# A change to a kernel

A Trainium2 kernel in Tile for eight cores. Each change is traced through the code before it is run; then its result is given, and at the end why.

## The inputs

From the reference program:

~~~python
D_MODEL = 2048
BATCH = 1
SEQ = 256
DEPTH = 1
CHUNK = 64
H_A = 8
DK_A = 128
DV_A = 128
D_A = H_A * DK_A
H_B = 8
DH_B = 128
D_B = H_B * DH_B
N_PAST_CHUNKS = 8
BAND = N_PAST_CHUNKS + 1
REL_FUTURE = CHUNK - 1
REL_PAST = 2 * CHUNK - 1
N_REL = REL_FUTURE + REL_PAST + 1
D_FF = -(-8 * D_MODEL // (3 * 256)) * 256
N_IN = 4 * D_A + 3 * D_B + 2 * D_MODEL
EPS = 1e-6
kernel_name = "hybrid_hgrn2_chunkattn_gated_block"
_drawn_inputs = setup_float32
def setup_float32(seed: int = 0) -> dict:
    key = jax.random.key(0)
    ks = jax.random.split(key, 16)
    f32 = jnp.float32
    def nrm(k, shape, scale):
        return jax.random.normal(k, shape, f32) * scale
    return {
        "x": nrm(ks[0], (BATCH, SEQ, D_MODEL), 1.0),
        "w_in": nrm(ks[1], (DEPTH, D_MODEL, N_IN), D_MODEL ** -0.5),
        "b_gate": nrm(ks[2], (DEPTH, 2 * D_MODEL), 0.02),
        "norm_mix": 1.0 + nrm(ks[3], (DEPTH, D_MODEL), 0.02),
        "norm_ffn": 1.0 + nrm(ks[4], (DEPTH, D_MODEL), 0.02),
        "hgrn_lb_logits": nrm(ks[5], (DEPTH + 1, D_A), 0.5),
        "hgrn_out_gain": 1.0 + nrm(ks[6], (DEPTH, D_A), 0.02),
        "q_gain": 1.0 + nrm(ks[7], (DEPTH, DH_B), 0.02),
        "k_gain": 1.0 + nrm(ks[8], (DEPTH, DH_B), 0.02),
        "rel_bias": nrm(ks[9], (DEPTH, H_B, N_REL), 0.1),
        "w_proj_a": nrm(ks[10], (DEPTH, D_A, D_MODEL), D_A ** -0.5),
        "w_proj_b": nrm(ks[11], (DEPTH, D_B, D_MODEL), D_B ** -0.5),
        "w_out": nrm(ks[12], (DEPTH, D_MODEL, D_MODEL), D_MODEL ** -0.5),
        "w_ffn_in": nrm(ks[13], (DEPTH, D_MODEL, 2 * D_FF), D_MODEL ** -0.5),
        "w_ffn_out": nrm(ks[14], (DEPTH, D_FF, D_MODEL), D_FF ** -0.5),
    }
def setup_float32(seed=0):
    import zlib
    import numpy as np
    out = dict(_drawn_inputs(seed))
    spreads = {}
    factors = {'b_gate': 8.0,
     'norm_mix': 5.508,
     'norm_ffn': 16.623,
     'hgrn_lb_logits': 2.881,
     'hgrn_out_gain': 7.943,
     'q_gain': 8.0,
     'k_gain': 8.0,
     'rel_bias': 24.472}
    for name, (base, spread) in spreads.items():
        noise = np.random.default_rng([zlib.crc32(name.encode()), seed]).standard_normal(out[name].shape)
        drawn = base * np.exp(spread * noise) if base else spread * noise
        out[name] = __import__('jax').numpy.asarray(drawn.astype(out[name].dtype))
    for name, factor in factors.items():
        out[name] = (out[name] * factor).astype(out[name].dtype)
    return out
def setup_inputs():
    return {k: jnp.asarray(v).astype(jnp.bfloat16) for k, v in setup_float32(0).items()}
~~~

## The kernel

This version passes the check below.

~~~python
import numpy as np
import ml_dtypes
from concourse import bass, mybir
ACT = mybir.ActivationFunctionType
OP = mybir.AluOpType
BF = mybir.dt.bfloat16
F32 = mybir.dt.float32
I32 = mybir.dt.int32
AX = mybir.AxisListType
GROUPS = [list(range(8))]
EIGHT = ("core_a", "core_b", "hbm")
EPS = 1e-6
D = 2048
KT = 16
FH = 704
SYNC = mybir.DependencyInfo(mybir.DependencyClass.Sync, mybir.DependencyReason.DATA)
LEVELS = (128, 64, 32, 16, 8, 4, 2, 1)
C_ID, C_J, C_MASK, C_BLK = 0, 128, 256, 448
def input_shard_spec():
    return {
        "norm_ffn": (None, EIGHT),
        "hgrn_lb_logits": (None, EIGHT),
        "hgrn_out_gain": (None, EIGHT),
        "rel_bias": (None, EIGHT, None),
        "w_proj_a": (None, None, EIGHT),
        "w_proj_b": (None, None, EIGHT),
        "w_out": (None, None, EIGHT),
        "w_ffn_out": (None, None, EIGHT),
    }
def _constants():
    c = np.zeros((128, 576), np.float32)
    c[:, C_ID : C_ID + 128] = np.eye(128)
    c[:, C_J : C_J + 128] = np.eye(128)[::-1]
    s = (np.arange(128) % 32)[:, None]
    t = np.arange(32)[None, :]
    for j, b in enumerate((16, 8, 4, 2, 1)):
        ok = (s // (2 * b) == t // (2 * b)) & (s % (2 * b) < b) & (t % (2 * b) >= b)
        c[:, C_MASK + 32 * j : C_MASK + 32 * j + 32] = ok
    c[:, C_MASK + 160 : C_MASK + 192] = s == t
    c[:, C_BLK : C_BLK + 128] = (np.arange(128)[:, None] // 32) == (np.arange(128)[None, :] // 32)
    return c.astype(ml_dtypes.bfloat16)
def kernel(tc, ins, outs):
    nc = tc.nc
    V, S, P, T, Q = nc.vector, nc.scalar, nc.gpsimd, nc.tensor, nc.sync
    out = outs[0]
    consts = nc.inline_tensor(_constants(), name="consts_tab")
    relx = nc.dram_tensor("relx", [384], BF)
    with (
        tc.sbuf_pool(name="sb", bufs=1) as sb,
        tc.psum_pool(name="psA", bufs=4) as psA,
        tc.psum_pool(name="psB", bufs=4) as psB,
        tc.manual_schedule(engines={mybir.EngineType.PE, mybir.EngineType.SP, mybir.EngineType.DVE, mybir.EngineType.Activation, mybir.EngineType.Pool}),
    ):
        def bank(pool=psA):
            return pool.tile([128, 512], F32, name="bank", tag="bank")
        def bankb():
            return bank(psB)
        def tl(shape, dt, name, tag=None):
            return sb.tile(shape, dt, name=name, tag=tag or name)
        cst = tl([128, 576], BF, "cst")
        zid = tl([128, 384], BF, "zid")
        ones = tl([128, 1], BF, "ones")
        ident = cst[:, C_ID : C_ID + 128]
        anti = cst[:, C_J : C_J + 128]
        mask = cst[:, C_MASK : C_MASK + 192]
        blk = cst[:, C_BLK : C_BLK + 128]
        w_fq = tl([128, KT, 256], BF, "w_fq", "s_fq")
        w_qk = tl([128, KT, 256], BF, "w_qk", "s_b")
        w_v = tl([128, 8, 256], BF, "w_v")
        w_ig = tl([128, KT, 256], BF, "w_ig", "s_ig")
        w_g = tl([128, KT, 512], BF, "w_g", "s_g")
        w_pa = tl([128, 8, 256], BF, "w_pa")
        w_pb = tl([128, 8, 256], BF, "w_pb")
        w_o = tl([128, KT, 256], BF, "w_o")
        w_fhi = tl([128, KT, 2, 320], BF, "w_fhi")
        w_half = tl([128, KT, 2, 64], BF, "w_half", "s_half")
        w_flo = tl([128, KT, 2, 384], BF, "w_flo")
        x_own = tl([128, 2, 256], BF, "x_own")
        x_sb = tl([128, 2, D], BF, "x_sb", "s_x")
        hT = tl([128, KT, 256], BF, "hT", "s_h")
        rmix = tl([16, 128], BF, "rmix")
        rows = tl([16, 128], BF, "rows")
        gmix = tl([128, 16], F32, "gmix")
        cols = tl([128, 16], F32, "cols")
        onesf = tl([128, 256], F32, "onesf")
        mhalf = tl([128, 4], F32, "mhalf")
        V.memset(rows[:], 0.0)
        V.memset(mhalf[:], -0.5)
        V.memset(onesf[:], 1.0)
        V.memset(ones[:], 1.0)
        V.memset(zid[:], 0.0)
        def rpow(dst, src):
            P.tensor_tensor(dst, src, mhalf[:, 0 : src.shape[-1]], OP.pow)
        snd = [[tl([128, 8, 128], BF, f"snd{i}{h}") for h in range(2)] for i in range(3)]
        for h in range(2):
            V.memset(snd[0][h][:], 0.0)
        order = []
        depth = [4]
        def load(dst, src, after=None):
            n = depth[0]
            i = Q.dma_start(out=dst, in_=src).ins
            for dep in ([order[-n].name] if len(order) >= n else []) + ([after.name] if after else []):
                tc.add_manual_dep(i, dep, SYNC, reason="load order")
            order.append(i)
            return i
        xv = ins["x"][0].rearrange("(h p) d -> p h d", p=128)
        for c in range(4):
            load(x_sb[:, :, 512 * c : 512 * c + 512], xv[:, :, 512 * c : 512 * c + 512])
            if c == 0:
                Q.dma_start(out=cst[:, 0:128], in_=consts[:, 0:128])
                Q.dma_start(out=rmix[:], in_=ins["norm_mix"][0, :].rearrange("(k p) -> k p", p=128))
        tc.keep_in_program_order(S.preload_act_table_set("natural_log_exp_and_others"))
        P.dma_start(out=rows[6:8], in_=ins["hgrn_lb_logits"][:, :])
        P.dma_start(out=rows[8:9], in_=ins["q_gain"][:, :])
        P.dma_start(out=rows[9:10], in_=ins["k_gain"][:, :])
        P.dma_start(out=rows[0:2], in_=ins["norm_ffn"][0, :].rearrange("(k p) -> k p", p=128))
        pid_q = nc.sync.partition_id()
        pid_p = nc.gpsimd.partition_id()
        pid_s = nc.scalar.partition_id()
        pid_v = nc.vector.partition_id()
        pid_t = nc.tensor.partition_id()
        rel_row = tl([1, 384], BF, "rel_row")
        gain_bc = tl([128, 128], BF, "gain_bc")
        for j in range(2):
            P.dma_start(
                out=rows[2 + 2 * j : 4 + 2 * j],
                in_=ins["b_gate"][0, bass.ds(pid_p * 256 + D * j, 256)].rearrange("(k p) -> k p", p=128),
            )
        P.dma_start(out=rel_row[:, 64:255], in_=ins["rel_bias"][0, :, :])
        P.dma_start(out=cst[:, 128:576], in_=consts[:, 128:576])
        P.dma_start(out=gain_bc[:], in_=ins["hgrn_out_gain"][0, :].partition_broadcast(128))
        wi = ins["w_in"][0].rearrange("(k p) n -> p k n", p=128)
        def load_pair(dst, ks, col, after=None):
            for k in ks:
                load(dst[:, k : k + 4], wi[:, k : k + 4, bass.ds(pid_q * 256 + col, 256)], after)
                after = None
        def load_gates(j, ks, after=None):
            for k in ks:
                load(
                    w_g[:, k : k + 4, 256 * j : 256 * j + 256],
                    wi[:, k : k + 4, bass.ds(pid_q * 256 + 7168 + D * j, 256)],
                    after,
                )
                after = None
        K4 = range(0, KT, 4)
        load_pair(w_fq, K4, 0)
        load_pair(w_qk, K4, 4096)
        load_pair(w_ig, K4[:2], 2048)
        for h in range(2):
            P.memset(snd[1][h][:], 0.0)
        def load_proj():
            for w, nm in ((w_pb, "w_proj_b"), (w_pa, "w_proj_a")):
                for k in range(0, 8, 4):
                    load(w[:, k : k + 4], ins[nm][0].rearrange("(k p) n -> p k n", p=128)[:, k : k + 4])
        def load_out(ks, after=None):
            for k in ks:
                load(w_o[:, k : k + 4], ins["w_out"][0].rearrange("(k p) n -> p k n", p=128)[:, k : k + 4], after)
                after = None
        wf = ins["w_ffn_in"][0].rearrange("(r e p) n -> p e r n", e=2, p=128)
        def load_ffn(hi, ks, after):
            t, c0, w = (w_fhi, 384, 320) if hi else (w_flo, 0, 384)
            n = ks.step
            for k in ks:
                for u in range(2):
                    load(t[:, k : k + n, u], wf[:, k // 8, k % 8 : k % 8 + n, bass.ds(pid_q * FH + 5632 * u + c0, w)], after)
                    after = None
        def warm(n):
            p = bank()
            for _ in range(n):
                T.matmul(p[:, 0:384], zid[:, 0:128], zid[:], start=True, stop=True)
        warm(3)
        pc = bankb()
        T.matmul(pc[:, 0:16], rmix[:], ident[0:16, 0:16], start=True, stop=True)
        V.tensor_copy(gmix[:], pc[:, 0:16])
        ss8 = tl([128, 2, 5], F32, "ss8")
        V.memset(ss8[:, :, 4:5], EPS)
        ss = tl([128, 2], F32, "ss")
        rstd = tl([128, 2], F32, "rstd")
        junk = tl([128, D], BF, "junk", "s_E")
        diag = tl([128, 256], F32, "diag")
        R = tl([128, 256], F32, "R")
        hbg = tl([128, 4], F32, "hbg")
        lb = tl([128, 8], F32, "lb")
        qk = tl([128, 1], F32, "qk")
        G = tl([128, 256], BF, "G")
        c1, lc2 = lb[:, 1:2], lb[:, 3:4]
        pqk = [bank() for _ in range(2)]
        def project_qk(ks):
            for k in ks:
                for h in range(2):
                    T.matmul(pqk[h][:, 0:256], hT[:, k, 128 * h : 128 * h + 128], w_qk[:, k], start=k == 0, stop=k == KT - 1)
        for c in range(4):
            for h in range(2):
                S.activation(junk[:, 512 * c : 512 * c + 512], x_sb[:, h, 512 * c : 512 * c + 512], ACT.Square, scale=D**-0.5, accum_out=ss8[:, h, c : c + 1])
        def transpose(c):
            if c == 3:
                V.reduce_sum(ss[:], ss8[:], axis=AX.X)
                rpow(rstd[:], ss[:])
            for h in range(2):
                pt = bankb()
                for j in range(4):
                    k = 4 * c + j
                    T.matmul(pt[:, 128 * j : 128 * j + 128], x_sb[:, h, 128 * k : 128 * k + 128], ident, start=True, stop=True)
                hs = slice(128 * h, 128 * h + 128)
                V.tensor_tensor(
                    hT[:, 4 * c : 4 * c + 4, hs],
                    pt[:].rearrange("p (k t) -> p k t", k=4),
                    gmix[:, 4 * c : 4 * c + 4].unsqueeze(2).to_broadcast([128, 4, 128]),
                    OP.mult,
                )
        def project_f(ks):
            for k in ks:
                for a in range(2):
                    T.matmul(pf[a][:, 0:256], w_fq[:, k, 128 * a : 128 * a + 128], hT[:, k], start=k == 0, stop=k == KT - 1)
        pf = [bank() for _ in range(2)]
        transpose(0)
        warm(2)
        transpose(1)
        warm(2)
        project_f(range(0, 4))
        transpose(2)
        project_f(range(4, 8))
        transpose(3)
        project_f(range(8, 12))
        T.matmul(pc[:, 16:32], rows[:], ident[0:16, 0:16], start=True, stop=True)
        project_f(range(12, KT))
        for h in range(2):
            V.tensor_scalar(diag[:, 128 * h : 128 * h + 128], ident, rstd[:, h : h + 1], None, OP.mult)
        P.tensor_copy(x_own[:], x_sb[:, :, bass.ds(pid_p * 256, 256)])
        for h in range(2):
            P.memset(snd[2][h][:], 0.0)
        trow = tl([1, 128], BF, "trow")
        srow = tl([1, 128], BF, "srow")
        def misc():
            V.tensor_copy(zid[:, 128:256], ident)
            V.memset(trow[:], 0.0)
            V.memset(srow[:], 0.0)
            V.memset(trow[:, 0:64], 1.0)
            V.memset(srow[:, 64:128], -1e30)
            V.tensor_copy(rel_row[:, 0:64], rel_row[:, 64:65].to_broadcast([1, 64]))
            V.tensor_copy(rel_row[:, 255:384], rel_row[:, 254:255].to_broadcast([1, 129]))
            P.dma_start(out=relx[:].rearrange("(o n) -> o n", o=1), in_=rel_row[:])
        def tables():
            V.tensor_copy(cols[:], pc[:, 16:32])
            V.tensor_tensor(lb[:, 0:1], cols[:, 7:8], cols[:, 6:7], OP.subtract)
            S.activation(lb[:, 0:1], lb[:, 0:1], ACT.Exp)
            V.tensor_tensor(qk[:], cols[:, 8:9], cols[:, 9:10], OP.mult)
            V.tensor_scalar(hbg[:], cols[:, 2:6], 0.5, None, OP.mult)
            V.tensor_scalar(lb[:, 0:1], lb[:, 0:1], 1.0, None, OP.add)
            V.tensor_scalar(qk[:], qk[:], 128.0**0.5, None, OP.mult)
            V.reciprocal(lb[:, 1:2], lb[:, 0:1])
            V.tensor_scalar(lb[:, 2:3], lb[:, 1:2], -1.0, 1.0, OP.mult, OP.add)
            V.tensor_scalar(lb[:, 2:3], lb[:, 2:3], 1e-30, None, OP.max)
        def scale_rows():
            pR = bankb()
            for h in range(2):
                w = slice(128 * h, 128 * h + 128)
                T.matmul(pR[:, w], onesf[:, 0:128], diag[:, w], start=True, stop=True)
            S.copy(R[:], pR[:, 0:256])
        x_in = tl([128, 2, 256], F32, "x_in")
        e_in = tl([128, 2, 256], F32, "e_in")
        l_in = tl([128, 2, 256], F32, "l_in")
        lf = tl([128, 256], F32, "lf")
        b = tl([128, 256], F32, "b")
        k_ = tl([128, 256], BF, "k_")
        q_ = tl([128, 256], BF, "q_")
        d = tl([128, 8, 256], F32, "d", "s_x")
        E_ = tl([128, 8, 256], BF, "E", "s_E")
        qke = tl([128, 16, 256], BF, "qke", "s_qk")
        qe, ke = qke[:, 0:8], qke[:, 8:16]
        natB = tl([128, 2, 256], BF, "natB")
        natI = tl([128, 2, 256], BF, "natI")
        natV = tl([128, 256], BF, "natV")
        def sides(ap, B):
            v = ap.rearrange("p (n w) -> p n w", w=2 * B)
            return v[:, :, 0:B], v[:, :, B : 2 * B]
        def level_diff(ls, p1, p2):
            for l in ls:
                B = LEVELS[l]
                bl, br = sides(b[:], B)
                dl, dr = sides(d[:, l], B)
                mid = bl[:, :, B - 1 : B].to_broadcast([128, 128 // B, B])
                (P if B in p1 else V).tensor_tensor(dl, mid, bl, OP.subtract)
                (P if B in p2 else V).tensor_tensor(dr, br, mid, OP.subtract)
        def level_mult(dst, src, l0, l1):
            n = l1 - l0
            V.tensor_tensor(dst[:, l0:l1], E_[:, l0:l1], src[:].unsqueeze(1).to_broadcast([128, n, 256]), OP.mult)
        def project(w):
            p = [bank() for _ in range(2)]
            n = w.shape[-1]
            for k in range(KT):
                for h in range(2):
                    T.matmul(p[h][:, 0:n], hT[:, k, 128 * h : 128 * h + 128], w[:, k], start=k == 0, stop=k == KT - 1)
                if k % 4 == 3 and k < KT - 1:
                    yield
            result["nat"] = p
        def sender(i, z, eng_pid, shift=0):
            return rcv[i][:].rearrange("p h (z s) f -> p h z s f", z=2)[:, :, z, bass.ds((eng_pid // 2 + 4 - shift) % 4, 1)]
        def half_major(ap):
            return ap.rearrange("p (h o f) -> p h o f", h=2, o=1)
        def hgrn_in(z):
            V.tensor_tensor(half_major(x_in[:, z]), sender(0, 1 - z, pid_v), half_major(R[:]), OP.mult)
            S.activation(e_in[:, z], x_in[:, z], ACT.Exp, scale=-1.0)
        def hgrn_f():
            V.tensor_scalar(e_in[:, 0], e_in[:, 0], 1e30, None, OP.min)
            S.activation(l_in[:, 0], e_in[:, 0], ACT.Ln, bias=onesf[:, 0:1])
            S.activation(lf[:], e_in[:, 0], ACT.Ln, bias=onesf[:, 0:1], scale=c1)
            V.tensor_scalar(e_in[:, 1], e_in[:, 1], 1e30, None, OP.min)
            V.tensor_tensor(lf[:], lf[:], l_in[:, 0], OP.subtract)
            V.tensor_tensor_scan(b[:], onesf[:], lf[:], 0.0, OP.mult, OP.add)
            V.tensor_tensor(e_in[:, 0], x_in[:, 0], l_in[:, 0], OP.add)
        def hgrn_kq():
            S.activation(k_[:], e_in[:, 0], ACT.Exp, scale=-1.0, bias=lc2)
            S.activation(l_in[:, 1], e_in[:, 1], ACT.Ln, bias=onesf[:, 0:1])
            S.activation(l_in[:, 1], l_in[:, 1], ACT.Exp, scale=-1.0)
            V.tensor_tensor(q_[:], x_in[:, 1], l_in[:, 1], OP.mult)
        def hgrn_exp(l0, l1):
            S.activation(E_[:, l0:l1], d[:, l0:l1], ACT.Exp)
        def side_mult(dst, src, s):
            for l, B in enumerate(LEVELS[:3]):
                V.tensor_tensor(sides(dst[:, l], B)[s], sides(E_[:, l], B)[s], sides(src[:], B)[s], OP.mult)
        anchors = {}
        kk = tl([128, 2, 128], F32, "kk")
        ksq = tl([128, 128], F32, "ksq")
        result = {}
        def attention():
            s4 = tl([128, 4], F32, "s4")
            r4 = tl([128, 4], F32, "r4")
            for h in range(2):
                S.activation(ksq[:], natB[:, 1, 128 * h : 128 * h + 128], ACT.Square, accum_out=s4[:, 2 + h : 3 + h])
            nb = natB[:, 0].rearrange("p (h c) -> p h c", h=2)
            V.tensor_tensor(kk[:], nb, nb, OP.mult)
            V.reduce_sum(s4[:, 0:2], kk[:], axis=AX.X)
            V.tensor_scalar(s4[:], s4[:], 128 * EPS, None, OP.add)
            yield
            S.activation(r4[:], s4[:], ACT.Ln)
            S.activation(r4[:], r4[:], ACT.Exp, scale=-0.5)
            yield
            qn = tl([128, 4, 128], BF, "qn")
            pt = bankb()
            for c in (2, 3, 0, 1):
                V.tensor_scalar(qn[:, c], natB[:, c // 2, 128 * (c % 2) : 128 * (c % 2) + 128], r4[:, c : c + 1], None, OP.mult)
            for c in (2, 3, 0, 1):
                T.matmul(pt[:, 128 * c : 128 * c + 128], qn[:, c], ident, start=True, stop=True)
            yield
            qT = tl([128, 256], BF, "qT")
            kT = tl([128, 256], BF, "kT")
            S.copy(kT[:], pt[:, 256:512])
            S.activation(qT[:], pt[:, 0:256], ACT.Copy, scale=qk[:])
            yield
            sc = bankb()
            for h, j in ((0, 0), (1, 0), (1, 1)):
                o = sc[:, 128 * (h + j) : 128 * (h + j) + 128]
                T.matmul(o, G[:, 0:128] if j == h else G[:, 128:256], anti, start=True, stop=False)
                if j == h:
                    T.matmul(o, trow[:], srow[:], start=False, stop=False)
                T.matmul(o, qT[:, 128 * h : 128 * h + 128], kT[:, 128 * j : 128 * j + 128], start=False, stop=True)
            yield
            mx = tl([128, 2], F32, "mx")
            sm = tl([128, 2], F32, "sm")
            pr = [tl([128, 128 + 128 * h], BF, f"pr{h}") for h in range(2)]
            ws = [slice(0, 128), slice(128, 384)]
            for h in range(2):
                V.reduce_max(mx[:, h : h + 1], sc[:, ws[h]], axis=AX.X)
            V.tensor_scalar(mx[:], mx[:], -1.0, None, OP.mult)
            for h in range(2):
                S.activation(pr[h][:], sc[:, ws[h]], ACT.Exp, bias=mx[:, h : h + 1], accum_out=sm[:, h : h + 1])
            yield
            V.reciprocal(sm[:], sm[:])
            for h in range(2):
                V.tensor_scalar(pr[h][:], pr[h][:], sm[:, h : h + 1], None, OP.mult)
            pp = bankb()
            for c in range(3):
                T.matmul(pp[:, 128 * c : 128 * c + 128], pr[0][:] if c == 0 else pr[1][:, 128 * c - 128 : 128 * c], ident, start=True, stop=True)
            pT = tl([128, 384], BF, "pT")
            S.copy(pT[:], pp[:, 0:384])
            yield
            po = bankb()
            T.matmul(po[:, 0:128], natV[:, 0:128], pT[:, 0:128], start=True, stop=True)
            T.matmul(po[:, 128:256], natV[:, 0:128], pT[:, 128:256], start=True, stop=False)
            T.matmul(po[:, 128:256], natV[:, 128:256], pT[:, 256:384], start=False, stop=True)
            for h in range(2):
                ys = tl([128, 128], BF, f"ysB{h}")
                anchors["yb"] = S.activation(ys[:], po[:, 128 * h : 128 * h + 128], ACT.Copy, scale=0.5).ins
                gather(yB[:, :, 128 * h : 128 * h + 128], ys[:])
        sc_a = bankb()
        V.memset(sc_a[:, 0:256], 0.0)
        def hgrn_scores():
            sc = sc_a
            sd = bankb()
            T.matmul(sc[:, 256:384], ke[:, 0, 0:128], qe[:, 0, 128:256], start=True, stop=True)
            for h in range(2):
                t0 = 128 * h
                T.matmul(sc[0:64, t0 + 64 : t0 + 128], ke[:, 1, t0 : t0 + 64], qe[:, 1, t0 + 64 : t0 + 128], start=True, stop=True)
                for m in range(2):
                    s0 = t0 + 64 * m
                    T.matmul(sc[64 * m : 64 * m + 32, s0 + 32 : s0 + 64], ke[:, 2, s0 : s0 + 32], qe[:, 2, s0 + 32 : s0 + 64], start=True, stop=True)
            for h in range(2):
                for m in range(4):
                    w = slice(128 * h + 32 * m, 128 * h + 32 * m + 32)
                    for j in range(6):
                        kk = ke[:, 3 + j, w] if j < 5 else k_[:, w]
                        qq = qe[:, 3 + j, w] if j < 5 else q_[:, w]
                        c = 192 * h + 32 * j
                        T.matmul(sd[32 * m : 32 * m + 32, c : c + 32], kk, qq, start=True, stop=True)
            xT = tl([128, 128], BF, "xT")
            S.copy(xT[:], sc[:, 256:384])
            yield
            mk = tl([128, 2, 6, 32], F32, "mk")
            V.tensor_tensor(
                mk[:],
                sd[:, 0:384].rearrange("p (h j t) -> p h j t", h=2, j=6),
                mask.rearrange("p (j t) -> p j t", j=6).unsqueeze(1).to_broadcast([128, 2, 6, 32]),
                OP.mult,
            )
            red = tl([128, 2, 32], F32, "red")
            V.reduce_sum(red[:], mk[:].rearrange("p h j t -> p h t j"), axis=AX.X)
            yield
            ex = tl([128, 2, 4, 32], F32, "ex")
            for h in range(2):
                V.tensor_tensor(ex[:, h], red[:, h].unsqueeze(1).to_broadcast([128, 4, 32]), blk.rearrange("p (m t) -> p m t", m=4), OP.mult)
            sT = tl([128, 2, 128], BF, "sT")
            V.tensor_tensor(sT[:], ex[:].rearrange("p h m t -> p h (m t)"), sc[:, 0:256].rearrange("p (h t) -> p h t", h=2), OP.add)
            result["xT"], result["sT"] = xT, sT
        def hgrn_out():
            xT, sT = result["xT"], result["sT"]
            po = po_a
            T.matmul(po[:, 0:128], sT[:, 0], natI[:, 0, 0:128], start=True, stop=True)
            T.matmul(po[:, 256:384], xT[:], natI[:, 0, 0:128], start=True, stop=False)
            T.matmul(po[:, 256:384], sT[:, 1], natI[:, 0, 128:256], start=False, stop=True)
            so = tl([128, 4], F32, "so")
            jk = tl([128, 129], BF, "jk2")
            ya = tl([128, 2, 128], BF, "ya")
            for h in range(2):
                S.activation(jk[:], po[:, 256 * h : 256 * h + 129], ACT.Square, scale=128**-0.5, accum_out=so[:, h : h + 1])
            rpow(so[:, 2:4], so[:, 0:2])
            yield
            py = bankb()
            for h in range(2):
                V.scalar_tensor_tensor(ya[:, h], po[:, 256 * h : 256 * h + 128], so[:, 2 + h : 3 + h], gg[:, h], OP.mult, OP.mult)
                T.matmul(py[:, 128 * h : 128 * h + 128], ya[:, h], ident, start=True, stop=True)
            for h in range(2):
                ys = tl([128, 128], BF, f"ysA{h}")
                anchors["ya"] = S.activation(ys[:], py[:, 128 * h : 128 * h + 128], ACT.Copy, scale=0.25).ins
                gather(yA[:, :, 128 * h : 128 * h + 128], ys[:])
        gg = tl([128, 2, 128], F32, "gg")
        def gate_t():
            S.activation(gg[:], natI[:, 1].rearrange("p (h c) -> p h c", h=2), ACT.Tanh, scale=0.5)
        def gate_a():
            gv = natI[:, 1].rearrange("p (h c) -> p h c", h=2)
            V.scalar_tensor_tensor(gg[:], gg[:], 1.0, gv, OP.add, OP.mult)
            V.tensor_tensor(gg[:], gg[:], gain_bc[:].unsqueeze(1).to_broadcast([128, 2, 128]), OP.mult)
        eg = tl([128, 4, 256], F32, "eg")
        pgs = {}
        def gate_mm(c, part):
            if part == 0:
                pgs[c] = bank()
            for k in range(8 * part, 8 * part + 8):
                T.matmul(pgs[c][:, 0:256], w_g[:, k, 128 * c : 128 * c + 128], hT[:, k], start=k == 0, stop=k == KT - 1)
        def gate_ev(c):
            xg = tl([128, 256], F32, f"xg{c}", ("x_in", "e_in")[c % 2])
            V.tensor_tensor(xg[:], pgs[c][:, 0:256], R[:], OP.mult)
            S.activation(eg[:, c], xg[:], ACT.Tanh, bias=hbg[:, c : c + 1], scale=0.5)
        def run(gen, n):
            for _ in range(n):
                next(gen, None)
        rcv = [tl([128, 2, 8, 128], BF, f"rcv{i}", t) for i, t in enumerate(("s_yB", "s_half", "s_y"))]
        pig = project(w_ig)
        att, scores = attention(), hgrn_scores()
        with tc.collective(replica_groups=GROUPS, shared_outs=[t[:, h] for t in rcv for h in range(2)], sems=6) as cc0:
            sems0 = list(cc0.sems)
            def put(i, h, p, shift=0):
                S.activation(
                    snd[i][h][:, bass.ds((pid_s + shift) % 4 * 2, 2)],
                    p[h][:, 0:256].rearrange("p (a c) -> p a c", a=2),
                    ACT.Copy,
                    scale=rstd[:, h : h + 1],
                )
            def swap(i, h):
                sem = sems0.pop(0)
                inc = cc0.remote_dma_broadcast_einops(rcv[i][:, h], snd[i][h][:], remote_sem=sem, rearrange="R p S f -> S p R f")
                cc0.wait_inc(sem, inc, acquire=[rcv[i][:, h]])
            def unpack(i, dst):
                for z in range(2):
                    V.tensor_copy(half_major(dst[:, z]), sender(i, z, pid_v))
            tables()
            for a in range(2):
                S.activation(snd[0][0][:, bass.ds(pid_s % 4 * 2 + a, 1)], pf[a][:, 0:128].unsqueeze(1), ACT.Copy)
            for a in (1, 0):
                anchors["s0"] = V.tensor_copy(snd[0][1][:, bass.ds(pid_v % 4 * 2 + a, 1)], pf[a][:, 128:256].unsqueeze(1)).ins
            for h in range(2):
                swap(0, h)
            load_pair(w_ig, K4[2:], 2048, anchors["s0"])
            for k in (0, 4):
                load(
                    w_v[:, k : k + 4],
                    wi[:, bass.ds(pid_q // 4 * 8 + k, 4), bass.ds((pid_q + 1) % 4 * 256 + 6144, 256)],
                )
            scale_rows()
            project_qk(range(0, KT))
            misc()
            hgrn_in(0)
            hgrn_in(1)
            for h in range(2):
                put(1, h, pqk)
                swap(1, h)
            S.activation(lb[:, 3:4], lb[:, 2:3], ACT.Ln)
            load_gates(0, K4)
            load_gates(1, K4[:2])
            P.dma_start(out=G[:], in_=bass.AP(relx, 0, [[1, 128], [1, 256]]))
            hgrn_f()
            level_diff(range(0, 3), (32,), (32,))
            hgrn_kq()
            run(pig, 4)
            hgrn_exp(0, 3)
            level_diff(range(3, 8), (16, 4), (8, 2))
            hgrn_exp(3, 6)
            for h in range(2):
                put(2, h, result["nat"])
            hgrn_exp(6, 8)
            unpack(1, natB)
            run(att, 1)
            side_mult(ke, k_, 0)
            side_mult(qe, q_, 1)
            run(att, 1)
            pv = [bank() for _ in range(2)]
            for k in range(8):
                for h in range(2):
                    T.matmul(
                        pv[h][:, 0:256],
                        hT[:, bass.ds(pid_t // 4 * 8 + k, 1), 128 * h : 128 * h + 128].rearrange("p o t -> p (o t)"),
                        w_v[:, k],
                        start=k == 0,
                        stop=k == 7,
                    )
            for h in range(2):
                put(2, h, pv, 1)
                swap(2, h)
            S.preload_act_table_set("exp_and_others")
            load_gates(1, K4[2:])
            load_proj()
            load_out(K4[:2])
            level_mult(ke, k_, 3, 6)
            level_mult(qe, q_, 3, 6)
            gate_mm(0, 0)
            run(att, 1)
            level_mult(ke, k_, 6, 8)
            level_mult(qe, q_, 6, 8)
            run(att, 1)
            gate_mm(0, 1)
            run(scores, 1)
            run(att, 1)
            run(scores, 1)
            run(att, 1)
            gate_mm(1, 0)
            run(scores, 1)
            unpack(2, natI)
            gate_t()
            V.tensor_tensor(half_major(natV[:]), sender(2, 0, pid_v, 1), sender(2, 1, pid_v, 1), OP.add)
            gate_a()
        po_a = bankb()
        for h in range(2):
            V.memset(po_a[:, 256 * h + 128 : 256 * h + 129], (EPS * 128) ** 0.5)
        yA = tl([128, 8, 256], BF, "yA", "s_y")
        yB = tl([128, 8, 256], BF, "yB", "s_yB")
        mAll = [tl([128, 2, 8, 128], BF, f"mAll{h}", ("s_E", "s_x")[h]) for h in range(2)]
        gAll = tl([128, 2, 8, 256], BF, "gAll", "s_qk")
        sAll = tl([8, 256], F32, "sAll")
        x1b = [tl([128, 2, 128], BF, f"x1b{h}") for h in range(2)]
        def proj(h, c):
            w = slice(128 * h, 128 * h + 128)
            pm = bank()
            for i, wt, y in ((0, w_pa, yA), (1, w_pb, yB)):
                o = pm[:, 128 * i : 128 * i + 128]
                for k in range(8):
                    T.matmul(o, wt[:, k, 128 * c : 128 * c + 128], y[:, k, w], start=k == 0, stop=k == 7)
            m2 = tl([128, 2, 128], F32, f"m2{c}")
            V.scalar_tensor_tensor(m2[:], eg[:, c::2, w], 1.0, pm[:, 0:256].rearrange("p (i t) -> p i t", i=2), OP.add, OP.mult)
            ms = tl([128, 128], BF, f"ms{h}{c}")
            anchors[f"m{h}{c}"] = V.tensor_tensor(ms[:], m2[:, 0], m2[:, 1], OP.add).ins
            return ms
        w2lo = tl([128, 8, 3, 256], BF, "w2lo", "s_b")
        w2hi = tl([128, 8, 2, 256], BF, "w2hi", "s_fq")
        w2h = tl([128, 4, 256], BF, "w2h", "s_ig")
        shared = [sAll[:]] + [y[:, :, 128 * h : 128 * h + 128] for y in (yA, yB) for h in range(2)]
        shared += [m[:, c] for m in mAll for c in range(2)]
        shared += [gAll[:, c, :, 128 * h : 128 * h + 128] for h in range(2) for c in range(2)]
        with tc.collective(replica_groups=GROUPS, shared_outs=shared, sems=13) as cc:
            sems = list(cc.sems)
            def gather(dst, src, pat="R p f -> S p R f"):
                sem = sems.pop(0)
                inc = cc.remote_dma_broadcast_einops(dst, src, remote_sem=sem, repeat=pat)
                cc.wait_inc(sem, inc, acquire=[dst])
            PAT3 = "R p c f -> S p R c f"
            out_a = hgrn_out()
            run(out_a, 1)
            gate_mm(1, 1)
            run(att, 1)
            run(out_a, 1)
            gate_mm(2, 0)
            run(att, 1)
            load_out(K4[2:], anchors["yb"])
            gate_ev(0)
            gate_ev(1)
            gate_mm(2, 1)
            gate_ev(2)
            gate_mm(3, 0)
            gate_mm(3, 1)
            gate_ev(3)
            for h in range(2):
                for c in range(2):
                    gather(mAll[h][:, c], proj(h, c)[:])
                    u = 2 * h + c
                    load(
                        w_fhi[:, u // 2 * 2 : u // 2 * 2 + 2, u % 2],
                        wf[:, 0, u // 2 * 2 : u // 2 * 2 + 2, bass.ds(pid_q * FH + 5632 * (u % 2) + 384, 320)],
                        anchors[f"m{h}{c}"],
                    )
            def wout(h):
                gx = tl([128, 2, 128], BF, f"gx{h}")
                px = [bank() for _ in range(2)]
                def part(e, c):
                    o = px[e][:, 0:128]
                    if c == 0:
                        T.matmul(o, x_own[:, h, 128 * e : 128 * e + 128], ident, start=True, stop=False)
                    for r in range(8):
                        i = T.matmul(o, w_o[:, 2 * r + c, 128 * e : 128 * e + 128], mAll[h][:, c, r], start=False, stop=c * r == 7)
                        if r == 0:
                            anchors[f"o{h}{e}{c}"] = i.ins
                part(0, 0)
                if h == 0:
                    part(1, 0)
                part(0, 1)
                for e in range(2):
                    if e == 1:
                        if h == 1:
                            part(1, 0)
                        part(1, 1)
                    o = px[e][:, 0:128]
                    anchors[f"g{h}"] = V.tensor_scalar(gx[:, e], o, cols[:, e : e + 1], None, OP.mult).ins
                    gather(gAll[:, e, :, 128 * h : 128 * h + 128], gx[:, e])
                return px
            def norm_out(h, px):
                sq = tl([128, 2, 128], BF, f"sq{h}")
                for e in range(2):
                    S.activation(sq[:, e], px[e][:, 0:128], ACT.Square)
                    V.tensor_copy(x1b[h][:, e], px[e][:, 0:128])
                for e in range(2):
                    T.matmul(pq[0:1, 128 * h : 128 * h + 128], ones[:, 0:1], sq[:, e], start=e == 0, stop=e == 1)
            pxs = [wout(h) for h in range(2)]
            pq = bankb()
            for h in range(2):
                norm_out(h, pxs[h])
            sr = tl([1, 256], F32, "sr")
            S.copy(sr[:], pq[0:1, 0:256])
            gather(sAll[:], sr[:], "R p f -> S (R p) f")
            load_ffn(True, K4[1:], anchors["g1"])
            load_ffn(False, K4, None)
            w2d = ins["w_ffn_out"][0].rearrange("(r f) n -> r f n", r=8)
            for f in range(2):
                for q in range(0, 8, 4):
                    load(w2hi[:, q : q + 4, f], w2d[q : q + 4, 384 + 128 * f : 512 + 128 * f].rearrange("r p n -> p r n"))
            for q in range(2):
                load(w2h[64 * q : 64 * q + 64], w2d.rearrange("(a z) f n -> z f a n", z=2)[q, 640:704])
            for f in range(3):
                for q in range(0, 8, 4):
                    load(w2lo[:, q : q + 4, f], w2d[q : q + 4, 128 * f : 128 + 128 * f].rearrange("r p n -> p r n"))
        aHi = tl([128, 8, 2, 256], BF, "aHi", "s_h")
        aLo = tl([128, 8, 3, 256], BF, "aLo", "s_g")
        aH = tl([128, 8, 256], BF, "aH", "s_y")
        fAll = [tl([128, 8, 256], BF, f"fAll{i}", t) for i, t in enumerate(("s_x", "s_yB"))]
        shared2 = [aH[0:64], aHi[:], aLo[:, :, 0:2], aLo[:, :, 2], fAll[0][:], fAll[1][:, :, 0:128], fAll[1][:, :, 128:256]]
        with tc.collective(replica_groups=GROUPS, shared_outs=shared2, sems=7) as cc:
            sems = list(cc.sems)
            rb = tl([128, 256], F32, "rb", "kk")
            s2 = tl([128, 4], F32, "s2")
            diag2 = tl([128, 256], F32, "diag2", "diag")
            def scale_a():
                pq = bankb()
                for h in range(2):
                    T.matmul(pq[:, h : h + 1], sAll[:, 128 * h : 128 * h + 128], onesf[0:8, 0:1], start=True, stop=True)
                V.tensor_scalar(s2[:, 0:2], pq[:, 0:2], 1.0 / D, EPS, OP.mult, OP.add)
                rpow(s2[:, 2:4], s2[:, 0:2])
                for h in range(2):
                    V.tensor_scalar(diag2[:, 128 * h : 128 * h + 128], ident, s2[:, 2 + h : 3 + h], None, OP.mult)
            def scale_b():
                pb = bankb()
                T.matmul(pb[:, 0:256], onesf[:, 0:128], diag2[:], start=True, stop=True)
                S.copy(rb[:], pb[:, 0:256])
            def ffn_hi():
                pg = [[bank(), bank()], [bank(), bank()], [bankb(), None]]
                for k in range(0, KT, 2):
                    S.copy(w_half[:, k : k + 2], w_fhi[:, k : k + 2, :, 256:320])
                for k in range(KT):
                    if k == 6:
                        scale_a()
                    if k == 13:
                        scale_b()
                    for j in range(3):
                        for u in range(2):
                            if j < 2:
                                w = w_fhi[:, k, u, 128 * j : 128 * j + 128]
                            elif u == 0:
                                w = w_half[:, k].rearrange("p u c -> p (u c)")
                            else:
                                continue
                            T.matmul(pg[j][u][:, 0:256], w, gAll[:, k // 8, k % 8], start=k == 0, stop=k == KT - 1)
                return pg
            def ffn_lo(j):
                pgu = [bankb(), bankb()] if j % 2 == 0 else [bank(), bank()]
                for u in range(2):
                    for k in range(KT):
                        T.matmul(pgu[u][:, 0:256], w_flo[:, k, u, 128 * j : 128 * j + 128], gAll[:, k // 8, k % 8], start=k == 0, stop=k == KT - 1)
                return pgu
            def glu(dst, gv, uv, n):
                z = tl([128, 256], F32, "z", "lf")
                V.tensor_tensor(z[0:n], gv, rb[0:n], OP.mult)
                ez = tl([128, 256], F32, "ez", "b")
                S.activation(ez[0:n], z[0:n], ACT.Tanh, scale=0.5)
                zu = tl([128, 256], F32, "zu", "l_in")
                V.scalar_tensor_tensor(zu[0:n], uv, 0.5, rb[0:n], OP.mult, OP.mult)
                V.tensor_tensor(zu[0:n], zu[0:n], z[0:n], OP.mult)
                V.scalar_tensor_tensor(dst, ez[0:n], 1.0, zu[0:n], OP.add, OP.mult)
            pg = ffn_hi()
            tH = pg[2][0]
            u5 = tl([64, 256], F32, "u5")
            S.copy(u5[:], tH[64:128, 0:256])
            actH = tl([64, 256], BF, "actH")
            glu(actH[:], tH[0:64, 0:256], u5[:], 64)
            gather(aH[0:64], actH[:])
            actHi = tl([128, 2, 256], BF, "actHi", "natB")
            actLo = tl([128, 3, 256], BF, "actLo", "mk")
            lo = [ffn_lo(0)]
            for j in range(2):
                glu(actHi[:, j], pg[j][0][:, 0:256], pg[j][1][:, 0:256], 128)
            gather(aHi[:], actHi[:], PAT3)
            for j in range(3):
                if j < 2:
                    lo.append(ffn_lo(j + 1))
                glu(actLo[:, j], lo[j][0][:, 0:256], lo[j][1][:, 0:256], 128)
                if j == 0:
                    V.tensor_copy(aH[64:128, 0:8:2], aH[0:64, 1:8:2])
                if j == 1:
                    gather(aLo[:, :, 0:2], actLo[:, 0:2], PAT3)
            gather(aLo[:, :, 2], actLo[:, 2])
            outs_ = ((0, 0, 256), (1, 0, 128), (1, 128, 128))
            pos = []
            for h, c0, n in outs_:
                po = bank()
                pos.append(po)
                cs = slice(c0, c0 + n)
                ts = slice(128 * h, 128 * h + 128)
                for e in range(2):
                    z0 = 128 - 128 * e + c0
                    T.matmul(po[:, 0:n], x1b[h][:, e], zid[:, z0 : z0 + n], start=e == 0, stop=False)
                for a in range(4):
                    T.matmul(po[:, 0:n], aH[:, 2 * a, ts], w2h[:, a, cs], start=False, stop=False)
                for i in range(2):
                    for r in range(8):
                        T.matmul(po[:, 0:n], aHi[:, r, i, ts], w2hi[:, r, i, cs], start=False, stop=False)
            for q, (h, c0, n) in enumerate(outs_):
                po = pos[q]
                cs = slice(c0, c0 + n)
                ts = slice(128 * h, 128 * h + 128)
                for j in range(3):
                    for r in range(8):
                        T.matmul(po[:, 0:n], aLo[:, r, j, ts], w2lo[:, r, j, cs], start=False, stop=j * r == 14)
                f = tl([128, n], BF, f"f{q}")
                S.copy(f[:], po[:, 0:n])
                gather(fAll[h][:, :, cs], f[:])
                if c0 + n == 256:
                    Q.dma_start(out=out[0, ts, :], in_=fAll[h][:].rearrange("p r c -> p (r c)"))
~~~

## The check

Each version is built for the chip and then run in the instruction-level simulator with its race detector on. The run must end, and the outputs must be finite and agree with the reference within bounds. A version can fail by a data race, a semaphore race, a deadlock, NaN or inf, wrong values, a read of memory that it has not written, or a refusal by the build. The simulator fills memory that was never written with NaN and refuses most reads of bytes that still belong to an earlier tile. Tile gives a tile its slot at its first write; tiles of one tag take their slots in the order in which the code first writes them, while other ready work may be reordered; a deadlock over slots is found when the kernel is built. The race detector takes semaphore waits and drains, with what follows from them, as order. Queue order serves between TensorE's matmuls and transposes, except in the row-tile case below; on another engine it does not order a compute instruction's write after an earlier compute instruction's read, whatever the distance. It also counts as data races, when nothing orders them, two engines on one PSUM bank and 32-partition quadrant, reads included; two matmuls from different row tiles of one tiling mode into one bank and quadrant; and two Pool instructions in which different Q7 cores both read or both write the same 16 partitions, the cores being counted from each operand's start partition. A wait on an engine's compute instruction covers its earlier compute instructions. Most reads of SBUF or PSUM bytes last written under another tensor's name are refused, padding included.

## Change 1, to the kernel above

~~~diff
--- before.py
+++ after.py
@@ -94,7 +94,7 @@
         snd = [[tl([128, 8, 128], BF, f"snd{i}{h}") for h in range(2)] for i in range(3)]
         for h in range(2):
             V.memset(snd[0][h][:], 0.0)
-        order = []
+        order, anchors, result = [], {}, {}
         depth = [4]
         def load(dst, src, after=None):
             n = depth[0]
@@ -145,7 +145,6 @@
         K4 = range(0, KT, 4)
         load_pair(w_fq, K4, 0)
         load_pair(w_qk, K4, 4096)
-        load_pair(w_ig, K4[:2], 2048)
         for h in range(2):
             P.memset(snd[1][h][:], 0.0)
         def load_proj():
@@ -192,6 +191,12 @@
         for c in range(4):
             for h in range(2):
                 S.activation(junk[:, 512 * c : 512 * c + 512], x_sb[:, h, 512 * c : 512 * c + 512], ACT.Square, scale=D**-0.5, accum_out=ss8[:, h, c : c + 1])
+        def scale_rows():
+            pR = bankb()
+            for h in range(2):
+                w = slice(128 * h, 128 * h + 128)
+                T.matmul(pR[:, w], onesf[:, 0:128], diag[:, w], start=True, stop=True)
+            result["pR"] = pR
         def transpose(c):
             if c == 3:
                 V.reduce_sum(ss[:], ss8[:], axis=AX.X)
@@ -202,6 +207,10 @@
                     k = 4 * c + j
                     T.matmul(pt[:, 128 * j : 128 * j + 128], x_sb[:, h, 128 * k : 128 * k + 128], ident, start=True, stop=True)
                 hs = slice(128 * h, 128 * h + 128)
+                if c >= 2 and h == 1:
+                    for j in range(4):
+                        S.activation(hT[:, 4 * c + j, hs], pt[:, 128 * j : 128 * j + 128], ACT.Copy, scale=gmix[:, 4 * c + j : 4 * c + j + 1])
+                    continue
                 V.tensor_tensor(
                     hT[:, 4 * c : 4 * c + 4, hs],
                     pt[:].rearrange("p (k t) -> p k t", k=4),
@@ -219,13 +228,14 @@
         warm(2)
         project_f(range(0, 4))
         transpose(2)
+        transpose(3)
         project_f(range(4, 8))
-        transpose(3)
+        T.matmul(pc[:, 16:32], rows[:], ident[0:16, 0:16], start=True, stop=True)
         project_f(range(8, 12))
-        T.matmul(pc[:, 16:32], rows[:], ident[0:16, 0:16], start=True, stop=True)
-        project_f(range(12, KT))
         for h in range(2):
             V.tensor_scalar(diag[:, 128 * h : 128 * h + 128], ident, rstd[:, h : h + 1], None, OP.mult)
+        scale_rows()
+        project_f(range(12, KT))
         P.tensor_copy(x_own[:], x_sb[:, :, bass.ds(pid_p * 256, 256)])
         for h in range(2):
             P.memset(snd[2][h][:], 0.0)
@@ -251,12 +261,6 @@
             V.reciprocal(lb[:, 1:2], lb[:, 0:1])
             V.tensor_scalar(lb[:, 2:3], lb[:, 1:2], -1.0, 1.0, OP.mult, OP.add)
             V.tensor_scalar(lb[:, 2:3], lb[:, 2:3], 1e-30, None, OP.max)
-        def scale_rows():
-            pR = bankb()
-            for h in range(2):
-                w = slice(128 * h, 128 * h + 128)
-                T.matmul(pR[:, w], onesf[:, 0:128], diag[:, w], start=True, stop=True)
-            S.copy(R[:], pR[:, 0:256])
         x_in = tl([128, 2, 256], F32, "x_in")
         e_in = tl([128, 2, 256], F32, "e_in")
         l_in = tl([128, 2, 256], F32, "l_in")
@@ -301,28 +305,13 @@
         def hgrn_in(z):
             V.tensor_tensor(half_major(x_in[:, z]), sender(0, 1 - z, pid_v), half_major(R[:]), OP.mult)
             S.activation(e_in[:, z], x_in[:, z], ACT.Exp, scale=-1.0)
-        def hgrn_f():
-            V.tensor_scalar(e_in[:, 0], e_in[:, 0], 1e30, None, OP.min)
-            S.activation(l_in[:, 0], e_in[:, 0], ACT.Ln, bias=onesf[:, 0:1])
-            S.activation(lf[:], e_in[:, 0], ACT.Ln, bias=onesf[:, 0:1], scale=c1)
-            V.tensor_scalar(e_in[:, 1], e_in[:, 1], 1e30, None, OP.min)
-            V.tensor_tensor(lf[:], lf[:], l_in[:, 0], OP.subtract)
-            V.tensor_tensor_scan(b[:], onesf[:], lf[:], 0.0, OP.mult, OP.add)
-            V.tensor_tensor(e_in[:, 0], x_in[:, 0], l_in[:, 0], OP.add)
-        def hgrn_kq():
-            S.activation(k_[:], e_in[:, 0], ACT.Exp, scale=-1.0, bias=lc2)
-            S.activation(l_in[:, 1], e_in[:, 1], ACT.Ln, bias=onesf[:, 0:1])
-            S.activation(l_in[:, 1], l_in[:, 1], ACT.Exp, scale=-1.0)
-            V.tensor_tensor(q_[:], x_in[:, 1], l_in[:, 1], OP.mult)
         def hgrn_exp(l0, l1):
             S.activation(E_[:, l0:l1], d[:, l0:l1], ACT.Exp)
         def side_mult(dst, src, s):
             for l, B in enumerate(LEVELS[:3]):
                 V.tensor_tensor(sides(dst[:, l], B)[s], sides(E_[:, l], B)[s], sides(src[:], B)[s], OP.mult)
-        anchors = {}
         kk = tl([128, 2, 128], F32, "kk")
         ksq = tl([128, 128], F32, "ksq")
-        result = {}
         def attention():
             s4 = tl([128, 4], F32, "s4")
             r4 = tl([128, 4], F32, "r4")
@@ -331,8 +320,8 @@
             nb = natB[:, 0].rearrange("p (h c) -> p h c", h=2)
             V.tensor_tensor(kk[:], nb, nb, OP.mult)
             V.reduce_sum(s4[:, 0:2], kk[:], axis=AX.X)
+            yield
             V.tensor_scalar(s4[:], s4[:], 128 * EPS, None, OP.add)
-            yield
             S.activation(r4[:], s4[:], ACT.Ln)
             S.activation(r4[:], r4[:], ACT.Exp, scale=-0.5)
             yield
@@ -469,6 +458,14 @@
         att, scores = attention(), hgrn_scores()
         with tc.collective(replica_groups=GROUPS, shared_outs=[t[:, h] for t in rcv for h in range(2)], sems=6) as cc0:
             sems0 = list(cc0.sems)
+            def put_v(i, h, p):
+                V.tensor_scalar(
+                    snd[i][h][:, bass.ds(pid_v % 4 * 2, 2)],
+                    p[h][:, 0:256].rearrange("p (a c) -> p a c", a=2),
+                    rstd[:, h : h + 1],
+                    None,
+                    OP.mult,
+                )
             def put(i, h, p, shift=0):
                 S.activation(
                     snd[i][h][:, bass.ds((pid_s + shift) % 4 * 2, 2)],
@@ -483,6 +480,7 @@
             def unpack(i, dst):
                 for z in range(2):
                     V.tensor_copy(half_major(dst[:, z]), sender(i, z, pid_v))
+            S.copy(R[:], result["pR"][:, 0:256])
             tables()
             for a in range(2):
                 S.activation(snd[0][0][:, bass.ds(pid_s % 4 * 2 + a, 1)], pf[a][:, 0:128].unsqueeze(1), ACT.Copy)
@@ -490,39 +488,47 @@
                 anchors["s0"] = V.tensor_copy(snd[0][1][:, bass.ds(pid_v % 4 * 2 + a, 1)], pf[a][:, 128:256].unsqueeze(1)).ins
             for h in range(2):
                 swap(0, h)
-            load_pair(w_ig, K4[2:], 2048, anchors["s0"])
+            load_pair(w_ig, K4, 2048, anchors["s0"])
             for k in (0, 4):
                 load(
                     w_v[:, k : k + 4],
                     wi[:, bass.ds(pid_q // 4 * 8 + k, 4), bass.ds((pid_q + 1) % 4 * 256 + 6144, 256)],
                 )
-            scale_rows()
             project_qk(range(0, KT))
             misc()
+            S.activation(lb[:, 3:4], lb[:, 2:3], ACT.Ln)
             hgrn_in(0)
             hgrn_in(1)
-            for h in range(2):
-                put(1, h, pqk)
+            V.tensor_scalar(e_in[:, 0], e_in[:, 0], 1e30, None, OP.min)
+            S.activation(l_in[:, 0], e_in[:, 0], ACT.Ln, bias=onesf[:, 0:1])
+            S.activation(lf[:], e_in[:, 0], ACT.Ln, bias=onesf[:, 0:1], scale=c1)
+            V.tensor_scalar(e_in[:, 1], e_in[:, 1], 1e30, None, OP.min)
+            put_v(1, 0, pqk)
+            put(1, 1, pqk)
+            for h in range(2):
                 swap(1, h)
-            S.activation(lb[:, 3:4], lb[:, 2:3], ACT.Ln)
+            V.tensor_tensor(e_in[:, 0], x_in[:, 0], l_in[:, 0], OP.add)
+            V.tensor_tensor(lf[:], lf[:], l_in[:, 0], OP.subtract)
+            V.tensor_tensor_scan(b[:], onesf[:], lf[:], 0.0, OP.mult, OP.add)
+            S.activation(k_[:], e_in[:, 0], ACT.Exp, scale=-1.0, bias=lc2)
+            S.activation(l_in[:, 1], e_in[:, 1], ACT.Ln, bias=onesf[:, 0:1])
+            S.activation(l_in[:, 1], l_in[:, 1], ACT.Exp, scale=-1.0)
             load_gates(0, K4)
             load_gates(1, K4[:2])
-            P.dma_start(out=G[:], in_=bass.AP(relx, 0, [[1, 128], [1, 256]]))
-            hgrn_f()
             level_diff(range(0, 3), (32,), (32,))
-            hgrn_kq()
-            run(pig, 4)
+            V.tensor_tensor(q_[:], x_in[:, 1], l_in[:, 1], OP.mult)
             hgrn_exp(0, 3)
             level_diff(range(3, 8), (16, 4), (8, 2))
+            P.dma_start(out=G[:], in_=bass.AP(relx, 0, [[1, 128], [1, 256]]))
+            run(pig, 4)
+            for h in range(2):
+                put(2, h, result["nat"])
             hgrn_exp(3, 6)
-            for h in range(2):
-                put(2, h, result["nat"])
             hgrn_exp(6, 8)
             unpack(1, natB)
             run(att, 1)
             side_mult(ke, k_, 0)
             side_mult(qe, q_, 1)
-            run(att, 1)
             pv = [bank() for _ in range(2)]
             for k in range(8):
                 for h in range(2):
@@ -533,9 +539,11 @@
                         start=k == 0,
                         stop=k == 7,
                     )
-            for h in range(2):
-                put(2, h, pv, 1)
-                swap(2, h)
+            put(2, 0, pv, 1)
+            swap(2, 0)
+            run(att, 1)
+            put(2, 1, pv, 1)
+            swap(2, 1)
             S.preload_act_table_set("exp_and_others")
             load_gates(1, K4[2:])
             load_proj()
@@ -547,20 +555,20 @@
             level_mult(ke, k_, 6, 8)
             level_mult(qe, q_, 6, 8)
             run(att, 1)
+            run(scores, 1)
             gate_mm(0, 1)
-            run(scores, 1)
             run(att, 1)
             run(scores, 1)
-            run(att, 1)
             gate_mm(1, 0)
-            run(scores, 1)
             unpack(2, natI)
             gate_t()
             V.tensor_tensor(half_major(natV[:]), sender(2, 0, pid_v, 1), sender(2, 1, pid_v, 1), OP.add)
+            run(scores, 1)
+            run(att, 1)
+            po_a = bankb()
+            for h in range(2):
+                V.memset(po_a[:, 256 * h + 128 : 256 * h + 129], (EPS * 128) ** 0.5)
             gate_a()
-        po_a = bankb()
-        for h in range(2):
-            V.memset(po_a[:, 256 * h + 128 : 256 * h + 129], (EPS * 128) ** 0.5)
         yA = tl([128, 8, 256], BF, "yA", "s_y")
         yB = tl([128, 8, 256], BF, "yB", "s_yB")
         mAll = [tl([128, 2, 8, 128], BF, f"mAll{h}", ("s_E", "s_x")[h]) for h in range(2)]
~~~

### Trace

1. The hunks, in order.
 - `order, anchors, result` are created early; the later `anchors = {}` and `result = {}` go.
 - The early `load_pair(w_ig, K4[:2], 2048)` goes (tag s_ig).
 - `scale_rows` moves up, leaves its bank in `result["pR"]` (psB) and loses its `S.copy(R...)`.
 - `transpose`: for c >= 2 and h == 1, four `S.activation` calls evict `pt` to `hT` instead of one Vector multiply.
 - `transpose(3)`, the `rows` matmul into `pc`, `diag` and `scale_rows()` move among the `project_f` calls.
 - `hgrn_f` and `hgrn_kq` are removed; their bodies go inline, reordered.
 - `attention`: the first yield moves above the `s4` add.
 - `put_v` is new: Vector writes `snd[1][0]` from `pqk[0]`.
 - `S.copy(R[:], result["pR"]...)` opens the collective.
 - All of `w_ig` loads after `anchors["s0"]`.
 - The `Ln` of `lb`, the G load, the puts of `snd[2]`, the `run(att)`/`run(scores)` calls and `po_a` with its memsets move.

2. Names. Is any read before it exists? `scale_rows` uses `bankb`, `onesf`, `diag` and `result`; all are bound above its first call. `project` writes `result["nat"]`, `anchors["s0"]` is set before `load_pair(w_ig, K4, 2048, anchors["s0"])`, and `c1, lc2` are slices of `lb` bound early. No call to `hgrn_f` or `hgrn_kq` remains. The `continue` sits after the inner `for j`, so it skips only the Vector multiply for that h.

3. `w_ig`. Trips k = 0, 4, 8, 12 each load four rows, so all 16 are written. The first waits on the Vector copy of `pf` into `snd[0][1]`. That copy needs `project_f`, thus `w_fq` and x, whose loads precede on the Sync queue. `w_qk` also precedes. The first reader is `run(pig, 4)`, whose four resumptions cover k = 0..3, 4..7, 8..11, 12..15, the last setting `result["nat"]` before `put(2, h, result["nat"])`. No cycle forms.

4. The new eviction. For c = 2, h = 1, j = 0..3 it writes `hT[:, 8..11, 128:256]` from `pt[:, 128*j : 128*j+128]` with scale `gmix[:, 8..11]`; for c = 3, rows 12..15. Vector still writes columns 0:128 of these rows, so every row is covered. `gmix` is F32 [128, 1] per call, the `pt` columns are token and partition is the feature, so per-partition scaling equals the broadcast multiply. The Trainium skill's PSUM page lets ScalarE read PSUM; the output is SBUF bf16. Could the j = 0 read meet the j = 3 matmul in the same bank? All four matmuls are written before the reads, and Tile serializes two engines within a bank of one tensor, so the read waits for them. Copy is a filler function of each table set.

5. psB slots (4). First writes in order: `pc`, eight `pt`, `pR`, `sc_a`. Suspicion: do `pc`, `pR` and `sc_a`, all held long, leave too few? While the `pt` banks run, only `pc` is held, leaving three slots. `pR` takes a slot when an earlier `pt` is evicted. `sc_a` then needs a second freed `pt`; the evictions on Vector and Scalar all precede `V.memset(sc_a...)` in the code, and the Scalar ones wait only on TensorE and `gmix`. So three are held at most, then `S.copy(R...)` frees `pR` and `tables` frees `pc`. The Scalar queue reaches `S.copy` without needing anything later than `scale_rows`. Closed.

6. `transpose(3)` before `project_f(4..7)`. Its `V.reduce_sum(ss...)` needs the eight Square accumulations, and these precede the new activations on Scalar. `rpow` is on Pool and precedes `P.tensor_copy(x_own...)`. `diag` on Vector needs `rstd`, and `scale_rows` on TensorE needs `diag`; none needs `project_f(12..15)`. The `pc[:, 16:32]` matmul clears written bits only; columns 0:16 were already read.

7. psA slots (4). Three warm banks, `pf` two, `pqk` two, `nat` two, `pv` two, then gates. `nat` needs the `pf` slots, freed by the Scalar and Vector copies into `snd[0]`. `pv` needs those of `pqk`, freed by `put_v(1, 0, pqk)` and `put(1, 1, pqk)`, both earlier. The gate bank gets a `nat` slot freed by `put(2, h, ...)`, which now stands even earlier.

8. `put_v`. Output `snd[1][0][:, pid_v % 4 * 2 : +2]` is [128, 2, 128], the input view matches, and `rstd` is an F32 per-partition scalar; one PSUM input is legal for VectorE. The other slices hold zeros from `P.memset(snd[1][h])`, ordered by Tile as a write after write. `swap(1, h)` comes after both puts. Vector and Scalar read `pqk[0]` and `pqk[1]`, separate banks, so no collision.

9. The inlined gate arithmetic. Order: clamp `e_in0`; `l_in0 = Ln(1+e)`; `lf = Ln(1+c1*e)`; clamp `e_in1`; puts; `e_in0 = x_in0 + l_in0`; `lf -= l_in0`; scan into `b`; `k_`; `l_in1`; `level_diff`; `q_`. Does overwriting `e_in0` beat the `lf` activation that reads it? The activation is earlier in code, so a cross-engine wait covers the overwrite. Both clamps precede the Ln reads. `lb[:, 3:4]` is written before `k_` uses `lc2`, and `lb[:, 2:3]` was final in `tables`. Values are unchanged.

10. G and `relx`. `misc()` writes `relx` by DMA; the G load still comes later in code, with its tracked dependence on `relx`, and before its first reader in the fifth attention part. Pool's `level_diff` pieces wait only on `b`, so moving G behind them cannot lock.

11. The `s4` add after the yield. The second resume now begins with it, between `swap(2, 0)` and `put(2, 1, pv, 1)`. Ln and Exp follow and still stand before `preload_act_table_set("exp_and_others")`.

12. Generator counts. Attention resumes in the first collective: after `unpack(1)`, after `swap(2, 0)`, after `gate_mm(0, 0)`, after the last `level_mult`, after `gate_mm(0, 1)`, and after the third scores part: six, then two later, eight in all as its parts require. Scores resumes three times. `ke` and `qe` levels 3..7 are written before scores part one, and `sT` before `hgrn_out`.

13. psB in the tail: `sc_a`, `pt` (part 3), `sd`, `sc` hold four. `pt` is freed by part 4 before `sc` is written; `po_a` is first written after `sc_a`, `sd` and `sc` had their last readers issued. Every release precedes its taker. `po_a` columns 128 and 384 are memset before the Square reads, and matmul start flags clear bits, not data. `gate_t` precedes `gate_a`.

14. Weighing. No fault was followed to a failure. The riskiest new access is Scalar reading `pt` and writing half of `hT` beside Vector, closed by the bank-level ordering and disjoint column halves; the `pR` hold is closed by the slot count of step 5. The forecast is a pass.

Verdict before the run: it passes the check (chance of passing: 87 in 100).

### Result

The version passed the check.

## Why change 1 passed

A near version read memory that it had not written, or went out of bounds:

~~~text
concourse.bass_interp.WorkerFailure: Worker process crashed during simulation: 1 (exit code 1), 2 (exit code 1), 3 (exit code 1), 4 (exit code 1), 6 (exit code 1), 7 (exit code 1), 8 (exit code 1)
Worker 1 raised RuntimeError: Attempt to read data for sbuf tensor lb_194 (id: 44) accessed memory that's uninitialized
(The other workers' errors are in this exception's `raised`, and on stderr.)
~~~

From that version to this one:

~~~diff
--- before.py
+++ after.py
@@ -497,4 +497,5 @@
             project_qk(range(0, KT))
             misc()
+            S.activation(lb[:, 3:4], lb[:, 2:3], ACT.Ln)
             hgrn_in(0)
             hgrn_in(1)
~~~

It holds because each column of `lb` is written before it is read. The change takes `hgrn_f` and `hgrn_kq` apart and inlines their lines. `lc2` is only a name for `lb[:, 3:4]`, and its one printed reader is the bias in `S.activation(k_[:], e_in[:, 0], ACT.Exp, scale=-1.0, bias=lc2)`. Its one writer is `S.activation(lb[:, 3:4], lb[:, 2:3], ACT.Ln)`. The change removes that writer from its place after the `swap(1, h)` loop and sets it before `hgrn_in(0)`, so removing it without adding it back is the easy slip.

The near version differs from this one by exactly that line. Without it, `tables()` still writes columns 0 to 2 and nothing writes column 3. Its run stopped at `Attempt to read data for sbuf tensor lb_194 (id: 44) accessed memory that's uninitialized`. The message names the tensor but not the column or the instruction; column 3, read as `k_`'s bias, follows from the code, as the only read column of `lb` left without a writer.

The deciding rule, that a version can fail by a read of memory that it has not written, comes from the check and the message. With the line present, its input `lb[:, 2:3]` is final in `tables()`, which precedes it, and Tile orders the Vector write, the Ln and the later Exp.

On a chip. No chip run of this version is shown, and a pass in the simulator leaves that open.

The trace in hindsight. The forecast was right. Step 9 decided it: "`lb[:, 3:4]` is written before `k_` uses `lc2`", with its input "final in `tables`"; the near version's failure ties to that very write. No conclusion of it fails. Step 10 is too narrow where it says that Pool's `level_diff` pieces "wait only on `b`": they write `d`, which shares the tag `s_x` with `x_sb`, so they also depend on the release of `x_sb`, whose readers all stand earlier; the order still cannot lock. The recounts agree: eight attention resumptions against eight parts, three for the scores, eight Square accumulations, four `w_ig` loads covering 16 rows. The pass settles the points of steps 5, 7 and 13, that the bank slots do not lock, which is found when the kernel is built, and, for the simulator, that of step 4, the Scalar eviction into half of `hT`. The closing step named that eviction and the held `pR` bank as the main risks and did not name the moved `Ln`.

To carry over. When helper functions are taken apart and their lines moved, list every column of a small table tile such as `lb` and find its writer ahead of each reader, including reads through an alias such as `lc2`.
